# A change to a kernel

A Trainium2 kernel in Tile for eight cores. Each change is traced through the code before it is run; then its result is given, and at the end why.

## The inputs

From the reference program:

~~~python
D_MODEL = 1024
BATCH = 1
SEQ = 512
DEPTH = 1
SB_HEADS = 8
SB_HEAD_DIM = 64
SB_BLOCK = 128
DN_HEADS = 4
DN_KEY_DIM = 128
DN_VALUE_DIM = 128
DN_CONV = 4
DN_CHUNK = 64
D_FF = 2816
N_MOD = 9
EPS = 1e-6
SB_W = SB_HEADS * SB_HEAD_DIM
DN_QK_W = DN_HEADS * DN_KEY_DIM
DN_V_W = DN_HEADS * DN_VALUE_DIM
IN_SPLITS = (SB_W, SB_W, SB_W, DN_QK_W, DN_QK_W, DN_V_W, DN_V_W, DN_HEADS, DN_HEADS, D_MODEL, D_MODEL)
IN_WIDTH = 3 * SB_W + 2 * DN_QK_W + 2 * DN_V_W + 2 * DN_HEADS + 2 * D_MODEL
kernel_name = "hybrid_stickbreak_gdn_macaron_adaln"
_drawn_inputs = setup_float32
def setup_float32(seed: int = 0) -> dict:
    key = jax.random.key(0)
    ks = jax.random.split(key, 24)
    nrm = lambda k, shape, fan_in: jax.random.normal(k, shape, jnp.float32) * (fan_in ** -0.5)
    gain = lambda k, shape: 1.0 + 0.02 * jax.random.normal(k, shape, jnp.float32)
    dt = jnp.exp(jax.random.uniform(ks[14], (DEPTH, DN_HEADS), jnp.float32, np.log(1e-3), np.log(1e-1)))
    return {
        "x": jax.random.normal(ks[0], (BATCH, SEQ, D_MODEL), jnp.float32),
        "c": jax.random.normal(ks[1], (BATCH, D_MODEL), jnp.float32),
        "w_ada": nrm(ks[2], (DEPTH, D_MODEL, N_MOD * D_MODEL), D_MODEL),
        "b_ada": 0.02 * jax.random.normal(ks[3], (DEPTH, N_MOD * D_MODEL), jnp.float32),
        "g_ffn1": gain(ks[4], (DEPTH, D_MODEL)),
        "w_ffn1_in": nrm(ks[5], (DEPTH, D_MODEL, 2 * D_FF), D_MODEL),
        "w_ffn1_out": nrm(ks[6], (DEPTH, D_FF, D_MODEL), D_FF),
        "g_mix": gain(ks[7], (DEPTH, D_MODEL)),
        "w_in": nrm(ks[8], (DEPTH, D_MODEL, IN_WIDTH), D_MODEL),
        "g_q_sb": gain(ks[9], (DEPTH, SB_HEAD_DIM)),
        "g_k_sb": gain(ks[10], (DEPTH, SB_HEAD_DIM)),
        "w_conv": nrm(ks[11], (DEPTH, DN_CONV, 2 * DN_QK_W + DN_V_W), DN_CONV),
        "a_log": jnp.log(jax.random.uniform(ks[12], (DEPTH, DN_HEADS), jnp.float32, 1.0, 16.0)),
        "dt_bias": dt + jnp.log(-jnp.expm1(-dt)),
        "g_dn_out": gain(ks[13], (DEPTH, DN_VALUE_DIM)),
        "w_up_sb": nrm(ks[15], (DEPTH, SB_W, D_MODEL), SB_W),
        "w_up_dn": nrm(ks[16], (DEPTH, DN_V_W, D_MODEL), DN_V_W),
        "w_out": nrm(ks[17], (DEPTH, D_MODEL, D_MODEL), D_MODEL),
        "g_ffn2": gain(ks[18], (DEPTH, D_MODEL)),
        "w_ffn2_in": nrm(ks[19], (DEPTH, D_MODEL, 2 * D_FF), D_MODEL),
        "w_ffn2_out": nrm(ks[20], (DEPTH, D_FF, D_MODEL), D_FF),
    }
def setup_float32(seed=0):
    import zlib
    import numpy as np
    out = dict(_drawn_inputs(seed))
    spreads = {}
    factors = {'g_ffn1': 6.603,
     'g_mix': 5.443,
     'g_q_sb': 32.003,
     'g_k_sb': 32.314,
     'g_dn_out': 24.198,
     'g_ffn2': 21.437}
    for name, (base, spread) in spreads.items():
        noise = np.random.default_rng([zlib.crc32(name.encode()), seed]).standard_normal(out[name].shape)
        drawn = base * np.exp(spread * noise) if base else spread * noise
        out[name] = __import__('jax').numpy.asarray(drawn.astype(out[name].dtype))
    for name, factor in factors.items():
        out[name] = (out[name] * factor).astype(out[name].dtype)
    return out
def setup_inputs():
    return {k: jnp.asarray(v).astype(jnp.bfloat16) for k, v in setup_float32(0).items()}
~~~

## The kernel

This version passes the check below. Parts that the changes do not touch are left out, as marked.

~~~python
import numpy as np
import ml_dtypes
import concourse.bass as bass
import concourse.tile as tile
from concourse import mybir
bf = mybir.dt.bfloat16
f32 = mybir.dt.float32
AF = mybir.ActivationFunctionType
ALU = mybir.AluOpType
ACT_E = mybir.EngineType.Activation
SP_E = mybir.EngineType.SP
G8 = [list(range(8))]
EPS = 1e-6
GP = [(0, 2), (2, 4), (4, 8)]
FK = [(0, 128), (128, 128), (256, 96)]
def input_shard_spec():
    ax = ("core_a", "core_b", "hbm")
    return {
        "w_ffn1_out": (None, ax, None),
        "w_ada": (None, ax, None),
        "c": (None, ax),
    }
BANKS = dict(
    pma=[0], pmb=[4], tp=[1, 2, 3, 4], rp=[5], pB=[7], rp2=[4], hp=[4], pab=[0, 5, 6, 1], pa=[2], pb=[3],
    po=[0, 5, 6, 1, 2, 3, 0, 5], pr=[6, 1], pq=[4], pf=[2, 3, 6], wps=[5], wpt=[1],
    pba=[1], pk0=[0], pk1=[4], pk2=[5], pqk=[7], pvz=[6], pgb=[2], pgc=[1], pc=[3], pss=[1], pkk=[4],
    pD0=[1], pD1=[4], pP=[2, 0], ptk=[7], pkq=[5], ptv=[3], pqn=[3], pks=[7], prr=[6], pvt=[1],
    zp=[7, 5, 0], lp=[5, 7, 0], pY=[2, 1], pM=[4], pE=[2], pS=[3], pO=[3], pf_=[4], pys=[2],
    pus=[6, 0], pud=[4, 2], pw=[7, 3], po3=[7, 4, 0], pws=[4, 6])
def _consts():
    i = np.arange(128)
    ident = np.eye(128)
    incl = (i[:, None] <= i[None, :]) * 1.0
    ut = (i[:, None] > i[None, :]) * 1.0
    blk = ((i[:, None] // 64) == (i[None, :] // 64)) * 1.0
    sel = np.zeros((128, 128))
    sel[64 + np.arange(64), np.arange(64)] = 1.0
    nmask = np.where(i[:, None] < i[None, :], 0.0, -1e30)
    lv = []
    for b in (1, 2, 4, 8, 16, 32, 64):
        jb, ib = i[:, None] // b, i[None, :] // b
        lv.append(-1.0 * ((jb % 2 == 0) & (ib == jb + 1)))
    arr = np.concatenate([ident, incl, ut, blk, sel, nmask] + lv + [ident] * 4 + [-ident], axis=1)
    return arr.astype(ml_dtypes.bfloat16), incl.astype(np.float32)
def kernel(tc, ins, outs):
    nc = tc.nc
    V, S, P, T = nc.vector, nc.scalar, nc.gpsimd, nc.tensor
    out = outs[0]
    cb_np, cf_np = _consts()
    cb_d = nc.inline_tensor(cb_np, name="cst_b")
    cf_d = nc.inline_tensor(cf_np, name="cst_f")
    with tc.sbuf_pool(name="sb", bufs=1) as pool, tc.psum_pool(name="ps", bufs=1) as pp, \
            tc.manual_schedule(engines={ACT_E, SP_E, mybir.EngineType.PE, mybir.EngineType.DVE}):
        def st(shape, dt, name, tag=None):
            return pool.tile(shape, dt, name=name, tag=tag or name)
        uses = {}
        def ps(shape, dt, name):
            seq = BANKS[name]
            uses[name] = uses.get(name, -1) + 1
            return pp.tile(shape, dt, name=name, tag="b%d" % seq[uses[name] % len(seq)])
        def mm(o, l, r, a, z, skip=False):
            T.matmul(o, lhsT=l, rhs=r, start=a, stop=z, skip_group_check=skip)
        def keep_warm(rhs, n, name="wps"):
            wps = ps([128, 512], f32, name)
            for _ in range(n):
                mm(wps[:, 0:rhs.shape[1]], rhs[:, 0:128], rhs, True, True)
        def after(load, trig):
            tc.add_manual_dep(load.ins, trig.ins.name,
                              mybir.DependencyInfo(mybir.DependencyClass.Sync, mybir.DependencyReason.DATA),
                              reason="load yields the DMA queues to the exchange")
        D = nc.sync.dma_start
        S.preload_act_table_set("natural_log_exp_and_others")
        ccol = st([128, 1], bf, "ccol")
        D(out=ccol[:], in_=ins["c"].rearrange("o p -> p o"))
        wa = st([128, 9216], bf, "wa", "t_wa")
        D(out=wa[:, 0:2048], in_=ins["w_ada"][0][:, 0:2048])
        cb = st([128, cb_np.shape[1]], bf, "cb")
        ident = cb[:, 0:128]
        m_incl, m_ut, m_blk, m_sel, m_neg = (cb[:, 128 * k:128 * k + 128] for k in range(1, 6))
        lvm = [cb[:, 768 + 128 * k:896 + 128 * k] for k in range(7)]
        ident4 = cb[:, 768 + 896:768 + 896 + 512]
        nident = cb[:, 2176:2304]
        xt = st([128, 4, 1024], bf, "xt", "t_xt")
        xsrc = ins["x"][0].rearrange("(b p) d -> p b d", p=128)
        S.dma_start(out=cb[:, 0:128], in_=cb_d[:, 0:128])
        D(out=xt[:, 0], in_=xsrc[:, 0])
        S.dma_start(out=xt[:, 1], in_=xsrc[:, 1])
        D(out=xt[:, 2], in_=xsrc[:, 2])
        S.dma_start(out=xt[:, 3], in_=xsrc[:, 3])
        rows = st([96, 128], bf, "rows")
        rows2 = st([14, 128], bf, "rows2")
        for k, n in enumerate(("g_ffn1", "g_mix", "g_ffn2")):
            D(out=rows[8 * k:8 * k + 8], in_=ins[n][0].rearrange("(k p) -> k p", p=128))
        D(out=rows[24:96], in_=ins["b_ada"][0].rearrange("(k p) -> k p", p=128))
        pid = nc.sync.partition_id()
        h = pid // 2
        par = pid % 2
        oth = (1 - par) * 64
        w1 = st([128, 8, 2, 352], bf, "w1", "t_w")
        w1s = ins["w_ffn1_in"][0].rearrange("(k p) n -> p k n", p=128)
        w1o = st([128, 3, 1024], bf, "w1o", "t_wo")
        nhalf = st([128, 4], f32, "nhalf")
        phalf = st([128, 4], f32, "phalf")
        ones = st([128, 128], bf, "ones")
        onesf = st([128, 128], f32, "onesf")
        epst = st([128, 1], f32, "epst")
        one1 = st([128, 1], f32, "one1")
        epf = st([128, 1], f32, "epf")
        V.memset(ones[:], 1.0)
        V.memset(epst[:], EPS)
        V.memset(one1[:], 1.0)
        V.memset(onesf[:], 1.0)
        P.memset(phalf[:], 0.5)
        P.memset(epf[:], 16.0 * 128.0 * EPS * EPS)
        zeros = st([128, 512], bf, "zeros")
        P.memset(zeros[:], 0.0)
        cs = st([128, 4], f32, "cs")
        chl = st([128, 2], bf, "chl")
        S.activation(cs[:, 0:1], ccol[:], AF.Exp, scale=-1.0)
        V.tensor_scalar(cs[:, 1:2], cs[:, 0:1], 1.0, None, op0=ALU.add)
        V.reciprocal(cs[:, 2:3], cs[:, 1:2])
        V.tensor_tensor(cs[:, 3:4], cs[:, 2:3], ccol[:], op=ALU.mult)
        V.tensor_copy(chl[:, 0:1], cs[:, 3:4])
        V.tensor_tensor(chl[:, 1:2], cs[:, 3:4], chl[:, 0:1], op=ALU.subtract)
        def ada(b0, b1, name):
            nb = b1 - b0
            pm = ps([128, nb, 2], f32, "pm" + name)
            for b in range(nb):
                mm(pm[:, b], wa[:, 128 * (b0 + b):128 * (b0 + b) + 128], chl[:], True, True)
            mine = st([128, nb], f32, "mm" + name)
            V.tensor_reduce(mine[:], pm[:], axis=mybir.AxisListType.X, op=ALU.add)
            every = st([128, 8, nb], f32, "me" + name)
            with tc.collective(replica_groups=G8, shared_outs=[every[:]], sems=1) as cc:
                inc = cc.remote_dma_broadcast_einops(every[:], mine[:], remote_sem=cc.sems[0],
                                                     repeat="R p f -> S p R f")
                cc.wait_inc(cc.sems[0], inc, acquire=[every[:]])
                trig = cc.last_trigger
            return every, trig
        def ada_sum(every, nb, name):
            red = st([128, nb], f32, "mr" + name)
            V.tensor_reduce(red[:], every[:].rearrange("p r b -> p b r"), axis=mybir.AxisListType.X, op=ALU.add)
            return red
        ev0, trig_a = ada(0, 16, "a")
        for q in range(4):
            for ab in (0, 1):
                dl = D(out=w1[:, 2 * q:2 * q + 2, ab],
                       in_=w1s[:, 2 * q:2 * q + 2, bass.ds(pid * 352 + 2816 * ab, 352)])
                if q == 0 and ab == 0:
                    after(dl, trig_a)
        D(out=w1o[:, 0:2], in_=ins["w_ffn1_out"][0][0:256].rearrange("(k p) n -> p k n", p=128))
        D(out=w1o[0:96, 2], in_=ins["w_ffn1_out"][0][256:352])
        D(out=wa[:, 2048:9216], in_=ins["w_ada"][0][:, 2048:9216])
        D(out=cb[:, 128:], in_=cb_d[:, 128:])
        cvs = ins["w_conv"][0]
        D(out=rows2[0:4], in_=cvs[:, bass.ds(h * 128 + 512, 128)])
        D(out=rows2[4:8], in_=cvs[:, bass.ds(h * 128, 128)])
        D(out=rows2[8:12, 0:64], in_=cvs[:, bass.ds(h * 128 + oth + 1024, 64)])
        D(out=rows2[8:12, 64:128], in_=cvs[:, bass.ds(pid * 64 + 1024, 64)])
        D(out=rows2[12:13, 0:64], in_=ins["g_q_sb"][:, :])
        D(out=rows2[12:13, 64:128], in_=ins["g_k_sb"][:, :])
        D(out=rows2[13:14, 0:64], in_=ins["g_dn_out"][0:1, bass.ds(oth, 64)])
        D(out=rows2[13:14, 64:128], in_=ins["g_dn_out"][0:1, bass.ds(par * 64, 64)])
        xo = st([64, 1024], bf, "xo")
        D(out=xo[:], in_=ins["x"][0][bass.ds(pid * 64, 64), :])
        cf = st([128, 128], f32, "cf")
        D(out=cf[:], in_=cf_d[:, :])
        al = st([128, 2], bf, "al")
        D(out=al[:, 0:1], in_=ins["a_log"][0:1, bass.ds(h, 1)].partition_broadcast(128))
        D(out=al[:, 1:2], in_=ins["dt_bias"][0:1, bass.ds(h, 1)].partition_broadcast(128))
        wsrc = ins["w_in"][0].rearrange("(k p) n -> p k n", p=128)
        wkq = st([128, 8, 3, 128], bf, "wkq")
        wvz = st([128, 8, 128], bf, "wvz")
        wba = st([128, 8, 2], bf, "wba")
        wqk = st([128, 8, 128], bf, "wqk")
        wr = st([128, 8, 2, 128], bf, "wr")
        D(out=wba[:, :, 0:1], in_=wsrc[:, :, bass.ds(h + 3584, 1)])
        D(out=wba[:, :, 1:2], in_=wsrc[:, :, bass.ds(h + 3588, 1)])
        D(out=wkq[:, :, 0], in_=wsrc[:, :, bass.ds(h * 128 + 2048, 128)])
        D(out=wkq[:, :, 1], in_=wsrc[:, :, bass.ds(h * 128 + 1536, 128)])
        ss = st([128, 8], f32, "ss")
        V.memset(ss[:], 0.0)
        junk = st([128, 2, 1024], bf, "junk", "t_part0")
        rx = st([128, 4], f32, "rx")
        rB = st([128, 512], f32, "rB")
        def sqv(b, o, n, col):
            V.scalar_tensor_tensor(junk[:, 1, o:o + n], xt[:, b, o:o + n], 1.0, xt[:, b, o:o + n],
                                   op0=ALU.mult, op1=ALU.mult, accum_out=ss[:, col:col + 1])
        def gains(red, b0, jsh, jsc, gofs, name):
            g = st([128, 8], f32, "g" + name)
            t = st([128, 16], f32, "gt_" + name)
            V.tensor_tensor(t[:, 0:8], red[:, 8 * jsc - b0:8 * jsc - b0 + 8], vecs[:, 24 + 8 * jsc:32 + 8 * jsc], op=ALU.add)
            V.scalar_tensor_tensor(g[:], t[:, 0:8], 1.0, vecs[:, gofs:gofs + 8], op0=ALU.add, op1=ALU.mult)
            V.tensor_tensor(t[:, 8:16], red[:, 8 * jsh - b0:8 * jsh - b0 + 8], vecs[:, 24 + 8 * jsh:32 + 8 * jsh], op=ALU.add)
            return g, t[:, 8:16]
        S.activation(junk[:, 0], xt[:, 0], AF.Square, accum_out=ss[:, 0:1])
        sqv(1, 0, 1024, 1)
        sqv(3, 0, 1024, 3)
        S.activation(junk[:, 0, 0:512], xt[:, 2, 0:512], AF.Square, accum_out=ss[:, 2:3])
        sqv(2, 512, 512, 4)
        V.tensor_tensor(ss[:, 2:3], ss[:, 2:3], ss[:, 4:5], op=ALU.add)
        rp = ps([128, 128], bf, "rp")
        tps = []
        for j in range(4):
            tp = ps([128, 2, 512], bf, "tp")
            tps.append(tp)
        for b in (1, 0, 3, 2):
            for k in range(8):
                T.transpose(tps[k // 2][:, k % 2, 128 * b:128 * b + 128], xt[:, b, 128 * k:128 * k + 128], ident)
            if b == 3:
                T.transpose(rp[:, 0:96], rows[0:96, :], ident[0:96, 0:96])
        vecs = st([128, 128], f32, "vecs")
# ... lines 212 to 217 left out
        def scale_x(k):
            if k % 2:
                S.activation(u1[:, k], tps[k // 2][:, k % 2], AF.Copy, scale=g1[:, k:k + 1])
            else:
                V.tensor_scalar(u1[:, k], tps[k // 2][:, k % 2], g1[:, k:k + 1], None, op0=ALU.mult)
        def split(v, name):
            t = st([128, 8, 2], bf, name)
            V.tensor_copy(t[:, :, 0], v)
            V.tensor_tensor(t[:, :, 1], v, t[:, :, 0], op=ALU.subtract)
            return t
        def shift_mm(w, sh, name):
            o = st([128, 3, 2], f32, name)
            pws = ps([128, 3, 2, 2], f32, "pws")
            for m, (c, wd) in enumerate(FK):
                for ab in (0, 1):
                    for k in range(8):
                        mm(pws[0:wd, m, ab], w[:, k, ab, c:c + wd], sh[:, k], k == 0, k == 7, True)
            V.tensor_reduce(o[:, 0:2], pws[:, 0:2], axis=mybir.AxisListType.X, op=ALU.add)
            V.tensor_reduce(o[0:96, 2], pws[0:96, 2], axis=mybir.AxisListType.X, op=ALU.add)
            return o
# ... lines 238 to 250 left out
        def rb1():
            pB = ps([128, 512], f32, "pB")
            for i in (0, 1):
                mm(pB[:], ones[:], dgx[:, i].rearrange("p b t -> p (b t)"), i == 0, i == 1)
            S.copy(rB[:, 0:256], pB[:, 0:256])
            V.tensor_copy(rB[:, 256:512], pB[:, 256:512])
            S.preload_act_table_set("silu_and_others")
# ... lines 258 to 260 left out
            def act(m, w, pa, pb):
                t = st([128, 2, 512], f32, "tg%d" % m, "t_part%d" % (m % 2))
                V.tensor_tensor(t[0:w, 0], pa[0:w], rB[0:w], op=ALU.mult)
                S.activation(sil[0:w, m], t[0:w, 0], AF.Silu, bias=ws1[0:w, m, 0:1])
                V.tensor_tensor(t[0:w, 1], pb[0:w], rB[0:w], op=ALU.mult)
                V.scalar_tensor_tensor(hid[0:w, m], t[0:w, 1], ws1[0:w, m, 1:2], sil[0:w, m],
                                       op0=ALU.add, op1=ALU.mult)
# ... lines 268 to 286 left out
            for grp in ((0, 1, 2, 3), (4, 5, 6, 7)):
                i = grp[0] // 4
                pos = [ps([128, 512], f32, "po") for _ in grp]
                for n in grp:
                    for k in (0, 1):
                        mm(pos[n % 4][:], wout[:, k, 128 * n:128 * n + 128], hid[:, k], k == 0, False)
                for n in grp:
                    mm(pos[n % 4][:], wout[0:96, 2, 128 * n:128 * n + 128], hid[0:96, 2], False, True)
                    src = pos[n % 4][:].rearrange("p (s t) -> p s t", s=8)
                    if n % 2 and gate is not None:
                        V.tensor_scalar(parts[i][:, :, n % 4], src, gate[:, n:n + 1], None, op0=ALU.mult)
                    elif n % 2:
                        V.tensor_copy(parts[i][:, :, n % 4], src)
                    else:
                        S.activation(parts[i][:, :, n % 4], src, AF.Copy,
                                     scale=1.0 if gate is None else gate[:, n:n + 1])
                    if n == 7 and late is not None:
                        late()
                if i == 0 and mid is not None:
                    mid()
            trigs = []
            with tc.collective(replica_groups=G8, shared_outs=[r[:] for r in recvs], sems=2) as cc:
                for i in (0, 1):
                    inc = cc.remote_dma_broadcast_einops(
                        recvs[i][:].rearrange("p r n t -> p r (n t)"), parts[i][:].rearrange("p r n t -> p r (n t)"),
                        remote_sem=cc.sems[i], rearrange="R p S f -> S p R f")
                    cc.wait_inc(cc.sems[i], inc, acquire=[recvs[i][:]])
                    trigs.append(cc.last_trigger)
            return recvs, trigs
        def bcn(ap, n=4):
            return ap.unsqueeze(2).to_broadcast([128, n, 64])
        def rsum(i, recvs, gate, hprev, hn):
            pr = ps([128, 4, 64], f32, "pr")
            for r in range(8):
                mm(pr[:], ident, recvs[i][:, r], r == 0, r == 7)
            if gate is None:
                V.tensor_tensor(hn[:, 4 * i:4 * i + 4], pr[:], hprev[:, 4 * i:4 * i + 4], op=ALU.add)
                return
            t = st([128, 4, 64], f32, "rt" + hn.name, "t_rt%d" % i)
            V.tensor_tensor(t[:], pr[:], bcn(gate[:, 4 * i:4 * i + 4]), op=ALU.mult)
            V.tensor_tensor(hn[:, 4 * i:4 * i + 4], t[:], hprev[:, 4 * i:4 * i + 4], op=ALU.add)
        def norm_gather(hn, g, s, name, produce):
            sq = st([128, 8, 64], bf, "sq" + name, "t_sq")
            hg = st([128, 8, 64], f32, "hg" + name, "t_hg")
            pq = ps([128, 64], f32, "pq")
            for i in (0, 1):
                produce(i)
                sl = slice(4 * i, 4 * i + 4)
                S.activation(sq[:, sl], hn[:, sl], AF.Square)
                P.tensor_tensor(hg[:, sl], hn[:, sl], bcn(g[:, sl]), op=ALU.mult)
            for k in range(8):
                mm(pq[:], ones[:], sq[:, k], k == 0, k == 7)
            keep_warm(sq[:].rearrange("p n t -> p (n t)"), 7)
            rb = st([128, 64], f32, "rb" + name, "t_rb")
            S.activation(rb[:], pq[:], AF.Ln, scale=1.0 / 1024, bias=epst[:])
            S.activation(rb[:], rb[:], AF.Exp, scale=-0.5)
            un, ug, uk = gather_tiles(name)
            for i, (a, b) in enumerate(GP):
                V.tensor_tensor(hg[:, a:b], hg[:, a:b], rb[:].unsqueeze(1).to_broadcast([128, b - a, 64]), op=ALU.mult)
                V.tensor_tensor(un[i][:], hg[:, a:b], bcn(s[:, a:b], b - a), op=ALU.add)
            keep_warm(un[2][:].rearrange("p n t -> p (n t)"), 1)
            return uk, gather(un, ug)
        def gather_tiles(name):
            un = [st([128, b - a, 64], bf, "un%d%s" % (i, name), "t_un%d" % i) for i, (a, b) in enumerate(GP)]
            ug = [st([128, 8, b - a, 64], bf, "ug%d%s" % (i, name), "t_ug%d" % i) for i, (a, b) in enumerate(GP)]
            def uk(k):
                i = 0 if k < 2 else 1 if k < 4 else 2
                return ug[i][:, :, k - GP[i][0]]
            return un, ug, uk
        def gather(un, ug):
            with tc.collective(replica_groups=G8, shared_outs=[t[:] for t in ug], sems=len(ug)) as cc:
                for i in range(len(ug)):
                    inc = cc.remote_dma_broadcast_einops(
                        ug[i][:].rearrange("p r n t -> p r (n t)"), un[i][:].rearrange("p n t -> p (n t)"),
                        remote_sem=cc.sems[i], repeat="R p f -> S p R f")
                    cc.wait_inc(cc.sems[i], inc, acquire=[ug[i][:]])
                return cc.last_trigger
        h0 = st([128, 8, 64], f32, "h0")
        md = {}
        def gate_half(j):
            g = st([128, 8], f32, "gt%d" % j)
            V.tensor_tensor(g[:], md["r1"][:, 8 * j - 16:8 * j - 8], vecs[:, 24 + 8 * j:32 + 8 * j], op=ALU.add)
            V.tensor_scalar(g[:], g[:], 0.5, None, op0=ALU.mult)
            return g
        def late1():
            md["r1"] = ada_sum(md["ev"], 56, "b")
            md["gt1"] = gate_half(2)
            md["2"] = gains(md["r1"], 16, 3, 4, 8, "2")
        def mid1():
            md["ev"] = ada(16, 72, "b")[0]
        rc1, trg1 = ffn(lambda k: u1[:, k], w1, w1o, "1", mid=mid1, late=late1)
        dl = D(out=wkq[:, :, 2, 0:64], in_=wsrc[:, :, bass.ds(h * 128 + oth + 2560, 64)])
        after(dl, trg1[0])
        D(out=wkq[:, :, 2, 64:128], in_=wsrc[:, :, bass.ds(pid * 64 + 2560, 64)])
        dl = D(out=wvz[:, :, 0:64], in_=wsrc[:, :, bass.ds(pid * 64 + 1024, 64)])
        after(dl, trg1[1])
        D(out=wvz[:, :, 64:128], in_=wsrc[:, :, bass.ds(pid * 64 + 3072, 64)])
        D(out=wqk[:, :, 0:64], in_=wsrc[:, :, bass.ds(pid * 64, 64)])
        D(out=wqk[:, :, 64:128], in_=wsrc[:, :, bass.ds(pid * 64 + 512, 64)])
        rp2 = ps([128, 128], bf, "rp2")
        T.transpose(rp2[:, 0:14], rows2[0:14, :], ident[0:14, 0:14])
        S.copy(vecs[:, 96:110], rp2[:, 0:14])
        hp = ps([128, 8, 64], bf, "hp")
        for k in range(8):
            T.transpose(hp[:, k], xo[:, 128 * k:128 * k + 128], ident[0:64, 0:64])
        S.copy(h0[:], hp[:])
        dg = st([128, 12, 128], bf, "dg")
        for k in range(12):
            S.activation(dg[:, k], ident, AF.Copy, scale=vecs[:, 96 + k:97 + k])
        pads = []
        for i in range(3):
            pd = st([128, 515], bf, "pad%d" % i)
            P.memset(pd[:, 0:3], 0.0)
            pads.append(pd)
        Pz = st([128, 6, 4, 128], bf, "Pz")
        P.memset(Pz[:], 0.0)
        h1 = st([128, 8, 64], f32, "h1")
        def prod1(i):
            rsum(i, rc1, md["gt1"], h0, h1)
            if i == 0:
                keep_warm(rc1[0][:].rearrange("p r n t -> p (r n t)")[:, 0:512], 3)
        u2, trg2 = norm_gather(h1, md["2"][0], md["2"][1], "u2", prod1)
        gqk = st([128, 1], f32, "gqk")
        V.tensor_copy(gqk[:], vecs[:, 108:109])
        V.tensor_scalar(gqk[0:64], vecs[0:64, 108:109], 0.125, None, op0=ALU.mult)
        gdn = st([128, 1], f32, "gdn")
        V.tensor_copy(gdn[:], vecs[:, 109:110])
        nea = st([128, 2], f32, "nea")
        V.tensor_copy(nea[:, 1:2], al[:, 1:2])
        S.activation(nea[:, 0:1], al[:, 0:1], AF.Exp)
        V.tensor_scalar(nea[:, 0:1], nea[:, 0:1], -1.0, None, op0=ALU.mult)
        gt2, gt3 = gate_half(5), gate_half(8)
        md["3"] = gains(md["r1"], 16, 6, 7, 16, "3")
        s3h = split(md["3"][1], "s3h")
        gg3 = st([128, 8], f32, "gg3")
        V.tensor_tensor(gg3[:], gt2[:], md["3"][0][:], op=ALU.mult)
        dl = D(out=wr[:, :, 0], in_=wsrc[:, :, bass.ds(pid * 128 + 3592, 128)])
        after(dl, trg2)
        D(out=wr[:, :, 1], in_=wsrc[:, :, bass.ds(pid * 128 + 4616, 128)])
        wup = st([128, 8, 1024], bf, "wup", "t_wa")
        D(out=wup[0:64], in_=ins["w_up_sb"][0].rearrange("(r p) n -> p r n", p=64))
        D(out=wup[64:128], in_=ins["w_up_dn"][0].rearrange("(r p) n -> p r n", p=64))
        wo = st([128, 8, 1024], bf, "wo", "t_wout")
        D(out=wo[:], in_=ins["w_out"][0].rearrange("(k p) n -> p k n", p=128))
        w2 = st([128, 8, 2, 352], bf, "w2", "t_w")
        w2s = ins["w_ffn2_in"][0].rearrange("(k p) n -> p k n", p=128)
        w2os = ins["w_ffn2_out"][0].rearrange("(r q) n -> q r n", r=8)
        w2o = {}
        def w2_load(name, tag, m, a, b):
            t = st([128, b - a, 1024], bf, name, tag)
            o, w = FK[m]
            for r in range(a, b):
                w2o[m, r] = t[0:w, r - a]
            return D(out=t[0:w], in_=w2os[o:o + w, a:b])
        for ab in (0, 1):
            D(out=w2[:, :, ab], in_=w2s[:, :, bass.ds(pid * 352 + 2816 * ab, 352)])
        def p3(t):
            return t.rearrange("p (r t) -> p r t", r=8)
        def c4(t):
            return t.rearrange("p (c t) -> p c t", c=4)
        def bc(a):
            return a.unsqueeze(2).to_broadcast([128, 4, 128])
        def stream(p, w):
            for k in range(8):
                mm(p3(p[:]), w[:, k], u2(k), k == 0, k == 7)
                yield
        def draw(it, n):
            for _ in range(n):
                next(it, None)
        kqv = st([128, 3, 512], bf, "kqv")
        kqs = st([128, 2, 512], bf, "kqs")
        pba = ps([128, 4, 2], f32, "pba")
        pkqv = [ps([128, 512], f32, "pk%d" % i) for i in range(3)]
        pvz = ps([128, 512], f32, "pvz")
        sk, sq_, sv = (stream(pkqv[i], wkq[:, :, i]) for i in range(3))
        svz = stream(pvz, wvz)
        def ba_part(ks):
            for tb in range(4):
                for q in (0, 1):
                    for k in ks:
                        mm(pba[64 * q:64 * q + 64, tb], u2(k)[:, 2 * tb + q], wba[:, k], False, k == 7, True)
        mm(pba[:].rearrange("p a b -> p (a b)"), zeros[:, 0:128], zeros[:, 0:8], True, False, True)
        for a, b in GP:
            ba_part(range(a, b))
            draw(sk, b - a)
            draw(sq_, b - a)
        aa = st([128, 4], f32, "aa")
        ab_ = st([128, 4], f32, "ab_")
        beta = st([128, 4], f32, "beta")
        gg = st([128, 4], f32, "gg")
        ggb = st([128, 4, 128], f32, "ggb", "t_ggb")
        V.tensor_scalar(aa[:], pba[:, :, 1], nea[:, 1:2], None, op0=ALU.add)
        S.activation(ab_[:], aa[:], AF.Abs)
        S.activation(ab_[:], ab_[:], AF.Exp, scale=-1.0)
        S.activation(ab_[:], ab_[:], AF.Ln, bias=one1[:])
        S.activation(beta[:], pba[:, :, 0], AF.Exp, scale=-1.0)
        S.preload_act_table_set("exp_and_others")
        V.tensor_copy(pads[0][:, 3:515], pkqv[0][:])
        V.scalar_tensor_tensor(gg[:], aa[:], 0.0, ab_[:], op0=ALU.max, op1=ALU.add)
        V.tensor_scalar(gg[:], gg[:], nea[:, 0:1], None, op0=ALU.mult)
        V.tensor_copy(ggb[:], bc(gg[:]))
        V.tensor_scalar(beta[:], beta[:], 1.0, None, op0=ALU.add)
        V.reciprocal(beta[:], beta[:])
        gc = st([128, 4], f32, "gc")
        egc = st([128, 4], f32, "egc")
        da = st([128, 4, 128], f32, "da")
        mx = st([128, 4096], bf, "mx", "t_xt")
        E_ = c4(mx[:, 0:512])
        ETS = c4(mx[:, 512:1024])
        LT = c4(mx[:, 1024:1536])
        AT = c4(mx[:, 1536:2048])
        RH = mx[:, 2048:3072].rearrange("p (c a t) -> p c a t", c=4, a=2)
        Y = mx[:, 3072:4096].rearrange("p (c a t) -> p c a t", c=4, a=2)
        egB = st([128, 4, 128], bf, "egB")
        egl = st([128, 4], f32, "egl")
        def conv_mm(i):
            pc = ps([128, 512], f32, "pc")
            def go():
                for j in range(4):
                    mm(pc[:], dg[:, 4 * i + j], pads[i][:, j:j + 512], j == 0, j == 3)
                    yield
            return pc, go()
        def conv_post(i, pc):
            th_ = st([128, 512], f32, "thc%d" % i, "t_thc%d" % (i % 2))
            S.activation(th_[:], pc[:], AF.Tanh, scale=0.5)
            return lambda: V.scalar_tensor_tensor(kqv[:, i], th_[:], 1.0, pc[:], op0=ALU.add, op1=ALU.mult)
        pc0, cv0 = conv_mm(0)
        draw(cv0, 4)
        pgc = ps([128, 4], f32, "pgc")
        mm(pgc[:], cf[:], gg[:], True, True)
        pgb = ps([128, 4, 128], f32, "pgb")
        for c in range(4):
            mm(pgb[:, c], ggb[:, c], cf[:], True, True)
        draw(sv, 4)
        S.copy(pads[1][:, 3:515], pkqv[1][:])
        conv_post(0, pc0)()
        V.tensor_tensor(kqs[:, 0], kqv[:, 0], kqv[:, 0], op=ALU.mult)
        V.tensor_copy(gc[:], pgc[:])
        for c in range(4):
            V.tensor_scalar(da[:, c], pgb[:, c], gc[:, c:c + 1], 0.0, op0=ALU.subtract, op1=ALU.min)
        S.activation(E_, da[:], AF.Exp)
        S.activation(egc[:], gc[:], AF.Exp)
        S.activation(egB[:], pgb[:], AF.Exp)
        S.activation(egl[:], pgb[:, :, 127], AF.Exp)
        pkk = ps([128, 4, 128], f32, "pkk")
        for c in range(4):
            kc = kqv[:, 0, 128 * c:128 * c + 128]
            mm(pkk[:, c], kc, kc, True, True)
        pss = ps([128, 4], f32, "pss")
        for c in range(4):
            mm(pss[:, c:c + 1], kqs[:, 0, 128 * c:128 * c + 128], ones[:, 0:1], True, True)
        draw(svz, 5)
        sse = st([128, 4], f32, "sse")
        V.tensor_scalar(sse[:], pss[:], 4.0 * EPS, None, op0=ALU.add)
        Sj = st([128, 4], f32, "Sj")
        V.reciprocal(Sj[:], sse[:])
        V.tensor_tensor(Sj[:], Sj[:], beta[:], op=ALU.mult)
        V.tensor_tensor(ETS, E_, m_incl.unsqueeze(1).to_broadcast([128, 4, 128]), op=ALU.mult)
        Nl = st([128, 7, 4, 128], bf, "Nl", "t_u1")
        for g in (0, 1):
            for c in (2 * g, 2 * g + 1):
                V.scalar_tensor_tensor(LT[:, c], pkk[:, c], Sj[:, c:c + 1], ETS[:, c], op0=ALU.mult, op1=ALU.mult)
            V.tensor_tensor(Nl[:, 0, 2 * g:2 * g + 2], LT[:, 2 * g:2 * g + 2],
                            lvm[0].unsqueeze(1).to_broadcast([128, 2, 128]), op=ALU.mult)
        for l in range(1, 7):
            P.tensor_tensor(Nl[:, l], LT, lvm[l].unsqueeze(1).to_broadcast([128, 4, 128]), op=ALU.mult)
        nk = st([128, 4], f32, "nk")
        P.tensor_tensor(nk[:], sse[:], phalf[:], op=ALU.pow)
        P.tensor_scalar(nk[:], nk[:], 2.0, None, op0=ALU.mult)
        kdf = st([128, 4], f32, "kdf")
        V.tensor_tensor(kdf[:], ETS[:, :, 127], Sj[:], op=ALU.mult)
        pc1, cv1 = conv_mm(1)
        draw(cv1, 4)
        sttq = conv_post(1, pc1)
        ptk = ps([128, 4, 128], bf, "ptk")
        for c in range(4):
            T.transpose(ptk[:, c], kqv[:, 0, 128 * c:128 * c + 128], ident)
        Kd = st([128, 4, 128], bf, "Kd")
        def rhk(c):
            S.activation(RH[:, c, 1], ptk[:, c], AF.Copy, scale=egc[:, c:c + 1])
            S.activation(Kd[:, c], ptk[:, c], AF.Copy, scale=kdf[:, c:c + 1])
        rhk(0)
        draw(sv, 2)
        pD = []
        Dsb = []
        for g in (0, 1):
            d = ps([128, 2, 2, 128], f32, "pD%d" % g)
            mm(d[:].rearrange("p a c t -> p (a c t)"), ident, ident4, True, False, True)
            pD.append(d)
        for g in (0, 1):
            for c in (0, 1):
                mm(pD[g][:, 0, c], Nl[:, 0, 2 * g + c], ident, False, False, True)
                mm(pD[g][:, 1, c], ident, Nl[:, 0, 2 * g + c], False, False, True)
            dsb = st([128, 2, 2, 128], bf, "Dsb%d" % g)
            Dsb.append(dsb)
        V.tensor_copy(Dsb[0][:], pD[0][:])
        S.copy(Dsb[1][:], pD[1][:])
        draw(sv, 2)
        S.copy(pads[2][:, 3:515], pkqv[2][:])
        def halves(ap, l, e):
            return ap.rearrange("p (j e b) -> p j e b", e=2, b=1 << l)[:, :, e]
        def halves2(ap, l, e):
            return ap.rearrange("p c (j e b) -> p c j e b", e=2, b=1 << l)[:, :, :, e]
        pPg = [ps([128, 2, 64], f32, "pP") for _ in (0, 1)]
        def lv_p(g, l):
            for c in (0, 1):
                mm(pPg[g][:, c].rearrange("p (j b) -> p j b", b=1 << l), Nl[:, l, 2 * g + c],
                   halves(Dsb[g][:, 0, c], l, 0), True, True, True)
        def lv_z(g, l):
            V.tensor_copy(halves2(Pz[:, l - 1, 2 * g:2 * g + 2], l, 0),
                          pPg[g][:].rearrange("p c (j b) -> p c j b", b=1 << l))
        def lv_u(g, l):
            pz = Pz[:, l - 1, 2 * g:2 * g + 2]
            for c in (0, 1):
                if l < 6:
                    mm(halves(pD[g][:, 0, c], l, 0), Dsb[g][:, 1, c], halves(pz[:, c], l, 0), False, False, True)
                mm(halves(pD[g][:, 1, c], l, 1), pz[:, c], halves(Dsb[g][:, 1, c], l, 1), False, l == 6, True)
        def lv_c(g, l):
            for a in ((0, 1) if l < 6 else (1,)):
                V.tensor_copy(halves2(Dsb[g][:, a], l, a), halves2(pD[g][:, a], l, a))
        def level(l, fills=()):
            f = list(fills) + [None] * 4
            def fill(i):
                if f[i] is not None:
                    f[i]()
            lv_z(0, l)
            fill(0)
            lv_u(0, l)
            if l > 1:
                lv_c(1, l - 1)
            fill(1)
            lv_p(1, l)
            lv_c(0, l)
            fill(2)
            if l < 6:
                lv_p(0, l + 1)
            lv_z(1, l)
            fill(3)
            lv_u(1, l)
            if l == 6:
                lv_c(1, 6)
        def D_(*its):
            def go():
                for it, n in its:
                    draw(it, n)
            return go
        lv_p(0, 1)
        level(1, [D_((svz, 1)), D_((svz, 2)), sttq])
        for c in range(1, 4):
            rhk(c)
        pqk = ps([128, 512], f32, "pqk")
        sqk = stream(pqk, wqk)
        gz = st([128, 512], f32, "gz")
        S.preload_act_table_set("silu_and_others")
        S.activation(gz[64:128], pvz[64:128], AF.Silu)
        pc2, cv2 = conv_mm(2)
        level(2, [D_((cv2, 1)), D_((cv2, 2)), D_((cv2, 1), (sqk, 1)), D_((sqk, 2))])
        S.activation(kqv[:, 2], pc2[:], AF.Silu)
        S.preload_act_table_set("natural_log_exp_and_others")
        QgT = st([128, 512], bf, "QgT")
        P.tensor_tensor(QgT[:], kqv[:, 1], egB[:].rearrange("p c t -> p (c t)"), op=ALU.mult)
        w2_load("w2o2", "wkq", 1, 0, 3)
        level(3, [D_((sqk, 2)), D_((sqk, 2)), D_((sqk, 1))])
        qks = st([128, 512], bf, "qks")
        S.activation(qks[:], pqk[:], AF.Square)
        vT = st([64, 512], bf, "vT")
        S.copy(vT[:], pvz[0:64])
        pkq = ps([128, 4, 128], f32, "pkq")
        def kq_mm():
            for c in range(4):
                mm(pkq[:, c], kqv[:, 0, 128 * c:128 * c + 128], kqv[:, 1, 128 * c:128 * c + 128], True, True)
        def at():
            for c in range(4):
                S.activation(AT[:, c], pkq[:, c], AF.Copy, scale=Sj[:, c:c + 1])
            P.tensor_tensor(AT, AT, ETS, op=ALU.mult)
        pqn = ps([128, 512], f32, "pqn")
        rqk = st([128, 512], f32, "rqk", "t_ggb")
        def qn_mm():
            mm(pqn[:], m_blk, qks[:], True, True)
            S.activation(rqk[:], pqn[:], AF.Ln, scale=1.0 / 64, bias=epst[:])
            S.activation(rqk[:], rqk[:], AF.Exp, scale=-0.5)
        tv = {}
        def tv_mm():
            ptv = tv["p"] = ps([128, 4, 128], bf, "ptv")
            for c in range(4):
                T.transpose(ptv[:, c], kqv[:, 2, 128 * c:128 * c + 128], ident)
        h1g = st([128, 8, 64], f32, "h1g", "dg")
        P.tensor_tensor(h1g[:], h1[:], bcn(md["3"][0][:], 8), op=ALU.mult)
        level(4, [kq_mm, qn_mm, at, tv_mm])
        for c in range(4):
            S.activation(RH[:, c, 0], tv["p"][:, c], AF.Copy, scale=nk[:, c:c + 1])
        prr = ps([128, 512], f32, "prr")
        sr0 = stream(prr, wr[:, :, 0])
        qkn = st([128, 512], bf, "qkn")
        pks = ps([64, 512], f32, "pks")
        kn = st([64, 512], bf, "kn")
        def ks_mm():
            mm(pks[:], m_sel[:, 0:64], qkn[:], True, True)
            S.copy(kn[:], pks[:])
        banks = [[(3, 0), (1, 128)], [(2, 0)], [(0, 0)]]
        sbt = {}
        sbn = {}
        sbl = {}
        def sb_scores(bi):
            w = sum(512 - 128 * b for b, _ in banks[bi])
            zp = ps([128, w], f32, "zp")
            for b, o in banks[bi]:
                wb = 512 - 128 * b
                mm(zp[:, o:o + wb], kn[:, 128 * b:128 * b + 128], qkn[0:64, 128 * b:512], True, False, True)
                mm(zp[:, o:o + 128], ident, m_neg, False, True, True)
            ls = st([128, w], f32, "ls%d" % bi, "t_ls%d" % bi)
            rp_ = st([128, w], f32, "rp%d" % bi, "t_rp%d" % bi)
            sp_ = st([128, w], bf, "sp%d" % bi)
            nl_ = st([128, w], bf, "nl%d" % bi)
            S.activation(ls[:], zp[:], AF.Abs)
            S.activation(ls[:], ls[:], AF.Exp, scale=-1.0)
            S.activation(ls[:], ls[:], AF.Ln, bias=one1[:])
            if bi < 2:
                S.activation(rp_[:], zp[:], AF.Relu)
                P.tensor_tensor(sp_[:], rp_[:], ls[:], op=ALU.add)
            wt_ = st([128, w], bf, "wT%d" % bi)
            for b, o in banks[bi]:
                sbt[b] = (sp_, nl_, wt_, o)
            sbn[bi] = (sp_, nl_, zp, ls, rp_, wt_)
        def sb_nl(bi):
            sp_, nl_, zp, ls, rp_, _ = sbn[bi]
            if bi == 2:
                V.scalar_tensor_tensor(sp_[:], zp[:], 0.0, ls[:], op0=ALU.max, op1=ALU.add)
            V.scalar_tensor_tensor(nl_[:], zp[:], 0.0, ls[:], op0=ALU.min, op1=ALU.subtract)
        def sb_weights_mm(bi):
            w = sum(512 - 128 * b for b, _ in banks[bi])
            lp = ps([128, w], f32, "lp")
            for b, o in banks[bi]:
                wb = 512 - 128 * b
                sp_, nl_, wt_, _ = sbt[b]
                mm(lp[:, o:o + wb], nident, nl_[:, o:o + wb], True, False, True)
                mm(lp[:, o:o + wb], m_ut, sp_[:, o:o + wb], False, b == 3, True)
                for b2 in range(b + 1, 4):
                    s2_, _, _, o2 = sbt[b2]
                    mm(lp[:, o + 128 * (b2 - b):o + wb], ones[:], s2_[:, o2:o2 + 512 - 128 * b2], False, b2 == 3, True)
            sbl[bi] = lp
        def sb_weights_exp(bi):
            S.activation(sbn[bi][5][:], sbl[bi][:], AF.Exp, scale=-1.0)
        level(5, [D_((sr0, 1)),
                  lambda: (draw(sr0, 1), V.scalar_tensor_tensor(qkn[:], pqk[:], gqk[:, 0:1], rqk[:], op0=ALU.mult, op1=ALU.mult)),
                  lambda: (draw(sr0, 1), ks_mm()), D_((sr0, 1))])
        S.activation(kqs[:, 1], kqv[:, 1], AF.Square, scale=float(np.sqrt(4.0 * 16384.0 * EPS)))
        level(6, [D_((sr0, 1)), lambda: sb_scores(0), D_((sr0, 1)), D_((sr0, 1))])
# ... lines 735 to 738 left out
        for g in (0, 1):
# ... lines 740 to 743 left out
            pYs.append(pY)
        draw(sr0, 8)
        S.copy(rs[:, :, 0], p3(prr[:]))
        sb_scores(2)
        prr = ps([128, 512], f32, "prr")
        sr1 = stream(prr, wr[:, :, 1])
        pM = ps([128, 2, 128], f32, "pM")
        MT = st([128, 2, 128], bf, "MT")
        Sts = [None]
        def y_copy(g, a):
            V.tensor_copy(Y[:, 2 * g:2 * g + 2, a], pYs[g][:, :, a])
        def mt(c):
            mm(pM[:, c - 1], Y[:, c, 1], Kd[:, c], True, True)
            V.scalar_tensor_tensor(MT[:, c - 1], ident, egl[:, c:c + 1], pM[:, c - 1], op0=ALU.mult, op1=ALU.subtract)
        def state(c):
            pS = ps([128, 128], f32, "pS")
            mm(pS[:], Kd[:, c], Y[:, c, 0], True, c == 0)
            if c:
                mm(pS[:], MT[:, c - 1], Sts[c][:], False, True)
            stt = st([128, 128], bf, "St%d" % (c + 1))
            V.tensor_copy(stt[:], pS[:])
            Sts.append(stt)
# ... lines 766 to 778 left out
        state(2)
        draw(sr1, 2)
        pvt = ps([128, 4, 64], bf, "pvt")
        for c in range(4):
# ... lines 783 to 792 left out
        V.tensor_copy(vsb[:], pvt[:])
        draw(sr1, 3)
        sqo = st([128, 512], bf, "sqo")
        S.activation(sqo[:], pOf, AF.Square)
# ... lines 797 to 809 left out
        sb_weights_exp(2)
        draw(sr1, 3)
        S.copy(rs[:, :, 1], p3(prr[:]))
        S.preload_act_table_set("silu_and_others")
        yT = st([128, 512], bf, "yT")
# ... lines 815 to 884 left out
        def act2(m, w, pa, pb):
            t = st([128, 2, 512], f32, "tf%d" % m, "t_part%d" % (m % 2))
            rb_ = rbg[0:w].rearrange("p r t -> p (r t)")
            V.tensor_tensor(t[0:w, 0], pa[0:w], rb_, op=ALU.mult)
            S.activation(sil[0:w, m], t[0:w, 0], AF.Silu, bias=wsb[0:w, m, 0:1])
            V.tensor_tensor(t[0:w, 1], pb[0:w], rb_, op=ALU.mult)
            V.scalar_tensor_tensor(hid[0:w, m], t[0:w, 1], wsb[0:w, m, 1:2], sil[0:w, m], op0=ALU.add, op1=ALU.mult)
        def fin(acc, m, w, ks):
            for k in ks:
                for ab in (0, 1):
                    mm(acc[ab][0:w], w2[:, k, ab, 128 * m:128 * m + w], u3(k), k == 0, k == 7)
# ... lines 896 to 934 left out
        def out_mm(i, a, b, ms):
            p = po3[i]
            for m in ms:
                w = FK[m][1]
                for r in range(8):
                    for n in range(a, b):
                        mm(p[:, n - a], w2o[m, r][:, 128 * n:128 * n + 128], hr[0:w, m, r],
                           False, m == 2 and r == 7, True)
        def finish(i, a, b):
            V.tensor_tensor(h3t[:, a:b], po3[i][:], gt3[:, a:b].unsqueeze(2).to_broadcast([128, b - a, 64]), op=ALU.mult)
            V.tensor_tensor(h3[:, a:b], h3t[:, a:b], h2[:, a:b], op=ALU.add)
        def turn(i, a, b):
            pf = ps([64, b - a, 128], bf, "pf")
            for n in range(a, b):
                T.transpose(pf[:, n - a], h3[:, n], ident)
            S.copy(fos[i][:], pf[:].rearrange("p n d -> p (n d)"))
        out_mm(0, *pieces[0], (0, 1))
        out_mm(1, *pieces[1], (0, 1))
# ... lines 953 to 971 left out
~~~

## The check

Each version is built for the chip and then run in the instruction-level simulator with its race detector on. The run must end, and the outputs must be finite and agree with the reference within bounds. A version can fail by a data race, a semaphore race, a deadlock, NaN or inf, wrong values, a read of memory that it has not written, or a refusal by the build. The simulator fills memory that was never written with NaN and refuses most reads of bytes that still belong to an earlier tile. Tile gives a tile its slot at its first write; tiles of one tag take their slots in the order in which the code first writes them, while other ready work may be reordered; a deadlock over slots is found when the kernel is built.

## Change 1, to the kernel above

~~~diff
--- before.py
+++ after.py
@@ -469,7 +469,7 @@
         for a, b in GP:
             ba_part(range(a, b))
             draw(sk, b - a)
-            draw(sq_, b - a)
+        draw(sq_, 4)
         aa = st([128, 4], f32, "aa")
         ab_ = st([128, 4], f32, "ab_")
         beta = st([128, 4], f32, "beta")
@@ -517,8 +517,7 @@
         pgb = ps([128, 4, 128], f32, "pgb")
         for c in range(4):
             mm(pgb[:, c], ggb[:, c], cf[:], True, True)
-        draw(sv, 4)
-        S.copy(pads[1][:, 3:515], pkqv[1][:])
+        draw(sq_, 2)
         conv_post(0, pc0)()
         V.tensor_tensor(kqs[:, 0], kqv[:, 0], kqv[:, 0], op=ALU.mult)
         V.tensor_copy(gc[:], pgc[:])
@@ -535,6 +534,9 @@
         pss = ps([128, 4], f32, "pss")
         for c in range(4):
             mm(pss[:, c:c + 1], kqs[:, 0, 128 * c:128 * c + 128], ones[:, 0:1], True, True)
+        draw(sq_, 2)
+        S.copy(pads[1][:, 3:515], pkqv[1][:])
+        draw(sv, 4)
         draw(svz, 5)
         sse = st([128, 4], f32, "sse")
         V.tensor_scalar(sse[:], pss[:], 4.0 * EPS, None, op0=ALU.add)
~~~

### Trace

1. The diff, hunk by hunk.
 - Hunk 1: `draw(sq_, b - a)` leaves the `for a, b in GP` loop and `draw(sq_, 4)` follows the loop. It touches `pkqv[1]`, named `pk1`, whose bank list is `pk1=[4]`.
 - Hunk 2: `draw(sv, 4)` and `S.copy(pads[1][:, 3:515], pkqv[1][:])` go away after the `pgb` loop, and `draw(sq_, 2)` takes their place. It touches `pk1` (bank 4), `pk2=[5]` and `pads[1]`.
 - Hunk 3: after the `pss` loop come `draw(sq_, 2)`, the copy into `pads[1]` and `draw(sv, 4)`, ahead of `draw(svz, 5)`. The `pkk` loop, `pkk=[4]`, now sits before them.

2. Counts of the streams. `stream` issues one matmul per `next`, with k from 0 to 7. `GP` gives 2 + 2 + 4 = 8, so `sk` is complete after the loop. `sq_` now receives 4 + 2 + 2 = 8, all before the copy: k = 0 carries start and k = 7 carries stop. `sv` still gets 4 + 2 + 2 = 8 before `S.copy(pads[2]...)`, and `svz` gets 5 + 1 + 2 = 8. No product is lost.

3. Is `pads[1]` filled before it is read? Its reader is `conv_mm(1)`, drawn by `draw(cv1, 4)`, which stands below hunk 3. Columns 0 to 2 come from `P.memset(pd[:, 0:3], 0.0)` and columns 3 to 514 from the moved copy. The copy's new place is still above the reader, so no unwritten byte is read.

4. Bank 5. `pk2` has its first write at the first `draw(sv, ...)`, now later. The previous holders of tag `b5` in this stretch are the `wps` tiles of `keep_warm`, written earlier in `norm_gather`. The next is a `zp` or `lp` tile, written only at `sb_scores` or later. Between the old and the new place of `draw(sv, 4)` the tiles first written are `pkk` (bank 4) and `pss` (bank 1), so bank 5 keeps its order.

5. Bank 4. The pool is `tc.psum_pool(name="ps", bufs=1)`, and the tag is `"b%d"`, so `pk1` and `pkk` both have tag `b4` with a single slot. `pk1` takes the slot at its first write, k = 0 in `draw(sq_, 4)`. `pkk` asks for the slot at its own first write, `mm(pkk[:, c], kc, kc, True, True)` with c = 0. The slot comes free only at the release of `pk1`, which depends on all accessors of `pk1`.

6. Which accessors of `pk1` stand before that write, and which after? Before: k = 0..3 from hunk 1 and k = 4, 5 from hunk 2. After: k = 6, 7 from the second `draw(sq_, 2)` and the read `S.copy(pads[1][:, 3:515], pkqv[1][:])`. In the earlier text all eight matmuls and the copy stood ahead of the `pkk` loop, so the release was reachable. That copy was the access that closed `pk1`'s life, and the move put it behind the next tenant.

7. Can the scheduler lift k = 6, 7 over the `pkk` matmuls? The context is opened with `tc.manual_schedule(engines={ACT_E, SP_E, mybir.EngineType.PE, mybir.EngineType.DVE})`, so the PE keeps the order written. The PE stream there reads: `sq_` k = 4, 5; `pkk` c = 0..3; `pss` c = 0..3; `sq_` k = 6, 7. Hence `pkk` c = 0 waits for the release of `pk1`; the release waits for `sq_` k = 6, 7 and the copy; and those two matmuls stand behind `pkk` c = 0 on the same PE queue. The Trainium skill's TensorE page gives that engine's reorder window to weight loads only, with matmuls in program order, so the hardware does not break the ring either. The cycle closes.

8. Would it instead run and overwrite `pk1`? That would need the slot to be handed over while accessors of `pk1` are still outstanding. The release carries a dependence on every accessor, including the later copy, so `pkk` gets no address before then. Wrong sums in `pk1`, or a read of another tile's bytes, therefore do not come first.

9. Remaining places. `pss` (bank 1) follows `pgc` (bank 1), whose reader `V.tensor_copy(gc[:], pgc[:])` stands above it, so tag `b1` has no such ring. `pD1` (bank 4) comes after `pkk`, whose readers, the `LT` products, precede it. The moved operands keep their engines and shapes, so legality is unchanged. No semaphore is written by hand here.

10. Weighing. The one fault is the ring on tag `b4`, and it is certain because both sides of it sit on the manually ordered PE. The forecast is a deadlock over the slot of bank 4, found while the kernel is built, before any value is computed.

Verdict before the run: it deadlocks (chance of passing: 2 in 100).

### Result

The version deadlocked.

~~~text
concourse.bass_interp.DeadlockException: Deadlock detected!
Tile h1g_1009 (needed by I-1010, InstTensorTensor from kernel.py::676) is waiting for a slot of tag 'dg' of pool 'sb' (bufs=1); all of that tag's slots are held by dg_564.
Tile pkk_831 (needed by I-832, InstMatmult from kernel.py::62) is waiting for a slot of tag 'b4' of pool 'ps' (bufs=1); all of that tag's slots are held by pk1_701.
Tile w2o2_977 (needed by I-978, InstDMACopy from kernel.py::440) is waiting for a slot of tag 'wkq' of pool 'sb' (bufs=1); all of that tag's slots are held by wkq_199.
If the tiles on a line above must be live at the same time, raise bufs= for their tag or give some of them another tag.
Core 0, ins I-833, InstMatmult from kernel.py::62 deadlocked waiting for instruction I-832, InstMatmult from kernel.py::62 to start in instruction I-833
Core 0, ins I-834, InstMatmult from kernel.py::62 deadlocked waiting for instruction I-832, InstMatmult from kernel.py::62 to start in instruction I-834
~~~

## Trying a fix

Steps 5 to 7 found it: pkk_831, needed by I-832, waits for tag b4 held by pk1_701, and I-833 and I-834 queue behind I-832. Moving pkk to bank 0 keeps every moved line, since pk0 is already copied out.

~~~diff
--- before.py
+++ after.py
@@ -24,5 +24,5 @@
     pma=[0], pmb=[4], tp=[1, 2, 3, 4], rp=[5], pB=[7], rp2=[4], hp=[4], pab=[0, 5, 6, 1], pa=[2], pb=[3],
     po=[0, 5, 6, 1, 2, 3, 0, 5], pr=[6, 1], pq=[4], pf=[2, 3, 6], wps=[5], wpt=[1],
-    pba=[1], pk0=[0], pk1=[4], pk2=[5], pqk=[7], pvz=[6], pgb=[2], pgc=[1], pc=[3], pss=[1], pkk=[4],
+    pba=[1], pk0=[0], pk1=[4], pk2=[5], pqk=[7], pvz=[6], pgb=[2], pgc=[1], pc=[3], pss=[1], pkk=[0],
     pD0=[1], pD1=[4], pP=[2, 0], ptk=[7], pkq=[5], ptv=[3], pqn=[3], pks=[7], prr=[6], pvt=[1],
     zp=[7, 5, 0], lp=[5, 7, 0], pY=[2, 1], pM=[4], pE=[2], pS=[3], pO=[3], pf_=[4], pys=[2],
~~~

Tag b0 then passes from pk0, read by the earlier copy into pads[0], to pkk, and after the LT products to the second pP tile, first written at level 1. Bank 4 passes from pk1 to pD1 after the moved copy. The waits on dg and wkq should clear with the PE queue. A pkk tile fills one bank, as before. The remaining risk is a second ring, but none is visible in the printed queues. Chance of passing: 94 in 100.

The patched version passed the check.

The run confirms that moving `pkk` off tag `b4` ends the deadlock, and that the waits on `dg` and `wkq` went with it; the patched version was not run on a chip. The patch cures the fault and gives up no line of the change. Bank 0 gains a tenant between `pk0` and the second `pP`. Drawing k = 6 and 7 and copying ahead of the `pkk` loop would part the lifetimes, at the cost of part of the move.

## Why change 1 failed

A slot is taken at a tile's first write and comes free only after the last access to the tile that holds it. The first half is stated in the check; the order of the accesses comes from the code and the manual schedule of the PE. Before the change, all eight `sq_` products and the copy into `pads[1]` stood ahead of the `pkk` loop, so one slot served both tiles.

On a chip. The build stops while the instructions are being ordered, so no program exists and nothing reaches a chip.

The trace in hindsight. Steps 5 to 7 decided it, and they hold.

Step 4 is false where it says of bank 5 "The next is a `zp` or `lp` tile, written only at `sb_scores` or later". `pkq=[5]` comes first, written by `kq_mm` inside `level(4, ...)`. Its conclusion stands, since the copy out of `pk2` precedes level 4.

The counts of 8 for `sq_`, `sv` and `svz` recount correctly. The deadlock bears out step 8: the slot was not handed over early. The trace named no second fault, and the patched version showed none. No deciding step rested on left-out lines.

To carry over. When part of an accumulation or its evacuating copy moves later in a manually ordered kernel, list every tile of the same single-slot tag first written between the old and the new place. For each, no remaining access to the earlier tile may wait behind its first write, be it by the order of one queue or through a dependence; otherwise give it another bank. Putting the earlier tile's last access ahead of that write is the simple way, but a copy that stands later on another engine closes a ring only if something ahead of it waits for the new tile.
